# A change to a kernel

A Trainium2 kernel in raw Bass. Each change is traced through the code before it is run; then its result is given, and at the end why.

## The inputs

From the reference program:

~~~python
D_MODEL = 1024
BATCH = 1
SEQ = 256
DEPTH = 2
GRID_W = 64
ROPE_THETA = 10000.0
EPS = 1e-6
Q_BLOCK = 128
MLA_HEADS = 8
MLA_Q_LORA = 256
MLA_KV_LORA = 128
MLA_NOPE = 64
MLA_ROPE = 32
MLA_V = 64
MLA_QK = MLA_NOPE + MLA_ROPE
GQA_HEADS = 8
GQA_KV_HEADS = 2
GQA_HEAD_DIM = 64
POOL_WINDOWS = (2, 4, 8, 16)
POOL_GROUPS = 4
POOL_GROUP = 128
POOL_WIDTH = POOL_GROUPS * POOL_GROUP
N_BRANCH = 3
MLA_OUT = MLA_HEADS * MLA_V
GQA_OUT = GQA_HEADS * GQA_HEAD_DIM
D_FF = 2816
CONV_W = 3
IN_SIZES = (MLA_Q_LORA, MLA_KV_LORA, MLA_ROPE,
            GQA_HEADS * GQA_HEAD_DIM, GQA_KV_HEADS * GQA_HEAD_DIM, GQA_KV_HEADS * GQA_HEAD_DIM,
            POOL_WIDTH, N_BRANCH * D_MODEL)
IN_WIDTH = (MLA_Q_LORA + MLA_KV_LORA + MLA_ROPE
            + (GQA_HEADS + 2 * GQA_KV_HEADS) * GQA_HEAD_DIM
            + POOL_WIDTH + N_BRANCH * D_MODEL)
PLE_DIM = 256
HEAD_DIM = 64
DIFF_HEADS = 4
DSA_HEADS = 8
IDX_HEADS = 8
IDX_DIM = 64
TOPK_MAX = 256
N_GROUPS = 4
D_EXPERT = 256
def setup_inputs(seed=0):
    out = dict(first_inputs(seed))
    for name, value in second_inputs(seed + 1).items():
        if name != "x":
            out[name + "_2"] = value
    return out
def setup_inputs(seed=0):
    import zlib
    import numpy as np
    out = dict(_drawn_inputs(seed))
    spreads = {}
    factors = {'mla_q_norm_g': 2.944,
     'mla_q_head_g': 2.921,
     'mla_k_head_g': 2.713,
     'gqa_q_head_g': 3.018,
     'gqa_k_head_g': 2.96,
     'ffn_conv_b': 2.801,
     'diff_subln_g_2': 8.0,
     'ln1_g_2': 2.866,
     'ln1_b_2': 2.937,
     'b_route_group_2': 8.0,
     'b_route_expert_2': 8.0,
     'ln2_g_2': 3.539,
     'ln2_b_2': 3.038}
    for name, (base, spread) in spreads.items():
        noise = np.random.default_rng([zlib.crc32(name.encode()), seed]).standard_normal(out[name].shape)
        drawn = base * np.exp(spread * noise) if base else spread * noise
        out[name] = __import__('jax').numpy.asarray(drawn.astype(out[name].dtype))
    for name, factor in factors.items():
        out[name] = (out[name] * factor).astype(out[name].dtype)
    return out
~~~

## The kernel

This version passes the check below. Parts that the changes do not touch are left out, as marked.

~~~python
from contextlib import ExitStack
import numpy as np
import concourse.bass as bass
from concourse import mybir
F32 = mybir.dt.float32
F32R = mybir.dt.float32r
I32 = mybir.dt.int32
ACT = mybir.ActivationFunctionType
ALU = mybir.AluOpType
AX_X = mybir.AxisListType.X
P = 128
S = 256
T = S // P
D = 1024
KD = D // P
DEPTH = 2
EPS = 1e-6
LN_EPS = 1e-5
MLA_H, MLA_QL, MLA_KVL, NOPE, ROPE, MLA_V = 8, 256, 128, 64, 32, 64
MLA_QK = NOPE + ROPE
GQA_H, GQA_KV, HD = 8, 2, 64
POOL_WINDOWS = (2, 4, 8, 16)
POOL_G = 4
D_FF = 2816
FF_STEPS = D_FF // S
# ... lines 26 to 33 left out
ROT = HD // 4
# ... lines 35 to 47 left out
def later(value, i, per):
    return value if i is None else i * per + value
# ... lines 50 to 61 left out
        self.eng, self.done, self.n, self.i, self.per = eng, done, 0, None, 0
# ... lines 63 to 66 left out
    def enter(self, i, per):
        self.i, self.per, self.n0 = i, per, self.n
# ... lines 69 to 75 left out
        self.filled_s, self.drained_s, self.use = filled, drained, {}
        for name, lot in order:
            self.use[name] = (lot, count[lot])
            count[lot] += 1
    def claim(self, pe, name, i=None, per=0):
        self.wait_before(pe, name, i, per)
        return self.use[name][0]
    def filled(self, name):
        return self.filled_s[self.use[name][0]]
    def drained(self, name):
        return self.drained_s[self.use[name][0]]
    def wait_filled(self, eng, name, i=None, per=0):
        lot, n = self.use[name]
        eng.wait_ge(self.filled_s[lot], later(n + 1, i, per))
        return lot
    def wait_before(self, eng, name, i=None, per=0):
        lot, n = self.use[name]
        if n:
            eng.wait_ge(self.drained_s[lot], later(n, i, per))
    def wait_drained(self, eng, name, i=None, per=0):
        lot, n = self.use[name]
        eng.wait_ge(self.drained_s[lot], later(n + 1, i, per))
class Stream:
    def __init__(self, K, L, names, widths, ends, loads, turn, free_after, wide_from=None, fourth=None,
                 by_pool=()):
        self.K, self.L, self.names, self.width, self.ends = K, L, names, widths, ends
        self.turn_chunks, self.turn_used, self.turn_lots = turn
        self.free_after, self.fourth = free_after, fourth
        self.at = {n: j for j, n in enumerate(names) if n}
        self.loads = loads
        self.landed, self.ready, self.used, self.before = {}, {}, {}, {}
        self.raw_slot, self.raw_free = {}, {}
        slot, last, ready, used = [0] * (RING + 1), [None] * RING, 0, 0
# ... lines 109 to 136 left out
    def wait_used(self, eng, name, i=None):
        if name in self.ends:
            lot = self.L.use[self.ends[name]][0]
            self.L.wait_filled(eng, self.ends[name], i, self.turn_lots[lot])
        else:
            eng.wait_ge(self.K.sig["chunk_used"], later(self.used[name], i, self.turn_used))
    def may_load(self, sp, name, i=None):
# ... lines 144 to 146 left out
        K, r, n = self.K, self.slot(name), self.columns(name)
# ... lines 148 to 154 left out
    def split_lo(self, dve, name, i=None):
        K, r, n = self.K, self.slot(name), self.columns(name)
        dve.wait_ge(K.sig["hi_ready"], later(self.ready[name], i, self.turn_chunks))
        dve.tensor_tensor(K.lo[:, r, 0:n], self.raw(name)[:, 0:n], K.hi[:, r, 0:n].bitcast(F32),
                          ALU.subtract).then_inc(K.sig["lo_ready"], 1)
    def hi_to(self, act, name, n=0):
        while self.next_hi <= min(self.at[name] + n, len(self.names) - 1):
            if self.names[self.next_hi]:
                self.split_hi(act, self.names[self.next_hi])
            self.next_hi += 1
    def lo_to(self, dve, name, n=0):
        while self.next_lo <= min(self.at[name] + n, len(self.names) - 1):
            chunk = self.names[self.next_lo]
            if chunk and chunk not in self.by_pool:
                self.lo_in_order(dve, chunk, self.names[self.next_lo - 1] in self.by_pool)
            self.next_lo += 1
# ... lines 171 to 178 left out
        K, r = self.K, self.slot(name)
        pe.wait_ge(K.sig["lo_ready"], later(self.ready[name], i, self.turn_chunks))
        return K.hi[:, r, :], K.lo[:, r, :]
    def done(self, last, name):
        if name not in self.ends:
            last.then_inc(self.K.sig["chunk_used"], 1)
# ... lines 185 to 188 left out
class Core:
    def __init__(self, nc, ctx, A):
        self.nc, self.A = nc, A
        self.sig = Signals(nc, ctx)
# ... lines 193 to 198 left out
        self.ident = self.tile("ident", [P, P])
        self.rope = self.tile("rope", [P, T, 96])
        self.stat = self.tile("stat", [P, 256])
        self.floor = self.base
        self.ps = [ctx.enter_context(nc.psum_tensor(f"lot{n}", [P, 2, 512], F32)) for n in range(4)]
        self.landed = [self.sig[f"landed{r}"] for r in range(RING + 1)]
        self.filled = [self.sig[f"filled{n}"] for n in range(6)]
        self.drained = [self.sig[f"drained{n}"] for n in range(6)]
# ... lines 207 to 211 left out
    def over(self, name, shape, offset, dtype=F32):
        return self.nc.alloc_sbuf_tensor_at(name, shape, dtype, offset=offset)
def token_product(K, ST, pe, out, xT, name, start, stop, k0, kn, n, tiles=range(T), c0=0, cn=None, i=None):
    w = [v[:, 0:kn * n].rearrange("p (k c) -> p k c", k=kn) for v in ST.parts(pe, name, i)]
    cn = n if cn is None else cn
    for t in tiles:
        for k in range(kn):
            last = mm3(pe, out(t), [v[:, k0 + k, t * P:(t + 1) * P] for v in xT],
                       [v[:, k, c0:c0 + cn] for v in w], start and k == 0, stop and k == kn - 1)
    return last
def project(K, L, ST, pe, name, chunks, n, xT, kn=4, turned=()):
    lot = L.claim(pe, name)
    for c, chunk in enumerate(chunks):
        for half in turned[c:c + 1] if len(chunks) > 1 else turned:
            L.wait_drained(pe, half)
        last = token_product(K, ST, pe, lambda t: K.ps[lot][:, t, 0:n], xT, chunk, c == 0, c == len(chunks) - 1,
                             c * kn, kn, n)
        ST.done(last, chunk)
    last.then_inc(L.filled(name), 1)
def transpose_x(K, L, pe, src, names, normed=None):
    for half, name in enumerate(names):
        if normed is not None:
            pe.wait_ge(normed, half + 1)
        lot = L.claim(pe, name)
        dst = K.ps[lot][:, :, :].rearrange("p a b -> p (a b)").rearrange("p (k s) -> p k s", k=4)
        for kk in range(4):
            for t in range(T):
                last = pe.transpose(dst[:, kk, t * P:(t + 1) * P],
                                    src[:, t, (4 * half + kk) * P:(4 * half + kk + 1) * P], K.ident[:, :])
        last.then_inc(L.filled(name), 1)
def flat(ap):
    return ap.rearrange("p a b -> p (a b)")
def act_hi(K, L, act, name, dst, src=None):
    lot = L.wait_filled(act, name)
    act.activation(dst, flat(K.ps[lot][:, :, :]) if src is None else src(lot), ACT.Copy)\
       .then_inc(K.sig[f"hi_{name}"], 1)
def dve_lo(K, L, dve, name, dst, hi, src=None):
    lot = L.use[name][0]
    dve.wait_ge(K.sig[f"hi_{name}"], 1)
    dve.tensor_tensor(dst, flat(K.ps[lot][:, :, :]) if src is None else src(lot), hi.bitcast(F32),
                      ALU.subtract).then_inc(L.drained(name), 1)
class Attention:
    def __init__(self, K, L, tag, units, q, k, v, scale, p, pt, mask=None, out=None, norms=None):
        self.K, self.L, self.tag, self.units = K, L, tag, units
        self.norms = norms
        self.q, self.k, self.v, self.scale, self.mask = q, k, v, scale, mask
# ... lines 258 to 260 left out
    def lots(tag, units, then=None, begun=False, out=3):
        order = [] if begun else [(f"{tag}S0", 0), (f"{tag}S1", 1)]
# ... lines 263 to 270 left out
    def scores(self, pe, u):
        lot = self.L.claim(pe, f"{self.tag}S{u}")
# ... lines 273 to 278 left out
        last.then_inc(self.L.filled(f"{self.tag}S{u}"), 1)
    def pe(self, pe, then=None, begun=False):
        K, L, tag = self.K, self.L, self.tag
# ... lines 282 to 284 left out
        for u in range(self.units):
# ... lines 286 to 291 left out
            self.pe_turn(pe, u).then_inc(L.filled(f"{tag}T{u}"), 1)
            L.wait_drained(pe, f"{tag}T{u}")
            L.claim(pe, f"{tag}O{u}")
            self.pe_out(pe, u).then_inc(L.filled(f"{tag}O{u}"), 1)
    def turn_probs(self, pe, u):
        pe.wait_ge(self.K.sig[f"{self.tag}_probs"], u + 1)
        self.L.claim(pe, f"{self.tag}T{u}")
        self.pe_turn(pe, u).then_inc(self.L.filled(f"{self.tag}T{u}"), 1)
    def outputs(self, pe, u):
        self.L.wait_drained(pe, f"{self.tag}T{u}")
        self.L.claim(pe, f"{self.tag}O{u}")
        self.pe_out(pe, u).then_inc(self.L.filled(f"{self.tag}O{u}"), 1)
    def turned(self, act, u, last_out=None):
# ... lines 305 to 308 left out
    def normalise(self, dve, link, u):
        K = self.K
        sums = K.stat[:, 200:208].rearrange("p (b n) -> p b n", b=2)
        inv = K.stat[:, 220:224]
# ... lines 313 to 319 left out
        self.weigh(dve, link, u, inv).then_inc(K.sig[f"{self.tag}_probs"], 1)
# ... lines 321 to 337 left out
    def copy_turned(self, act):
        src, dst = (a.rearrange("p (h c q) -> p h c q", h=2, c=T)
# ... lines 340 to 358 left out
    def weigh(self, dve, link, u, inv):
        p = self.p[:, u % 2, :].rearrange("p (h t k) -> p h t k", h=2, t=T)
        inv = inv.rearrange("p (h t) -> p h t", h=2).unsqueeze(3).to_broadcast([P, 2, T, S])
# ... lines 362 to 364 left out
    def exps(self, act, u, last_turned=None):
        K, L, tag = self.K, self.L, self.tag
        sums = K.stat[:, 200:208].rearrange("p (b n) -> p b n", b=2)
# ... lines 368 to 371 left out
        lot = L.use[f"{tag}S{u}"][0]
        p = self.p[:, u % 2, :].rearrange("p (n k) -> p n k", n=4)
        s = p if self.mask is not None else flat(K.ps[lot][:, :, :]).rearrange("p (n k) -> p n k", n=4)
        for n in range(4):
            k = self.keys[n % T]
            last = act.activation(p[:, n, 0:k], s[:, n, 0:k], ACT.Exp, bias=neg[:, u % 2, n:n + 1],
                                  scale=self.norms(u)[:, n // T, n % T:n % T + 1] if self.norms is not None else
# ... lines 379 to 381 left out
    def act(self, act, then=None, begun=False):
        K, L, tag = self.K, self.L, self.tag
        def turned(u):
# ... lines 385 to 401 left out
    def maxima(self, dve, link, u, last_turned=None):
        K, L, tag = self.K, self.L, self.tag
        neg = K.stat[:, 208:216].rearrange("p (b n) -> p b n", b=2)
        top = K.stat[:, 216:220]
        lot = L.wait_filled(dve, f"{tag}S{u}")
# ... lines 407 to 431 left out
    def dve(self, dve, link, then=None, begun=False):
        K, L, tag = self.K, self.L, self.tag
        sums = K.stat[:, 200:208].rearrange("p (b n) -> p b n", b=2)
        inv = K.stat[:, 220:224]
        def normalise(u):
# ... lines 437 to 443 left out
            self.weigh(dve, link, u, inv).then_inc(K.sig[f"{tag}_probs"], 1)
# ... lines 445 to 456 left out
def ffn_chunks(steps):
    names = ["G0", "U0", None]
    for e in range(1, steps):
        names += [f"G{e}", f"U{e}", f"D{e - 1}"]
    return names + [f"D{steps - 1}"]
def ffn_ends(steps):
    return {f"U{e}": f"H{e}" for e in range(steps)} | {f"D{e}": f"Y{e}t1" for e in range(steps)}
def ffn_lots(steps):
# ... lines 465 to 471 stand in the diff
    with eng.Fori(0, turns) as i:
        if enter:
            enter(i)
        step(1, i)
        step(2, i)
    if leave:
        leave(turns)
# ... lines 479 to 496 left out
def ffn_pe(K, L, ST, pe, steps, xT, h):
    def hidden(e, i=None):
        lot = L.claim(pe, f"H{e}", i, 1)
# ... lines 500 to 506 left out
        last.then_inc(L.filled(f"H{e}"), 1)
    def down(e, i=None):
        pe.wait_ge(K.sig["h_lo"], later(e + 1, i, 2))
        for t in range(T):
# ... lines 511 to 515 left out
                               [v[:, k, n * 512:(n + 1) * 512] for v in w], k == 0, k == T - 1)
            last.then_inc(L.filled(f"Y{e}t{t}"), 1)
    hidden(0)
    def step(e, i):
        hidden(e + 1, i)
# ... lines 521 to 527 stand in the diff
    def step(e, i):
        first(e, i)
        ST.split_hi(act, f"U{e + 1}", i)
        second(e, i)
        ST.split_hi(act, f"D{e}", i)
        high(e, i)
        if e + 2 < steps:
# ... lines 535 to 545 stand in the diff
           .then_inc(K.sig["h_lo"], 1)
    def sums(e, i):
        for t in range(T):
            L.wait_filled(dve, f"Y{e}t{t}", i, 2)
            L.wait_before(dve, f"Y{e}t{t}", i, 2)
            add(e, i, t).then_inc(L.drained(f"Y{e}t{t}"), 1)
    def step(e, i):
        first(e, i)
        ST.split_lo(dve, f"U{e + 1}", i)
        second(e, i)
        if e > 0:
            sums(e - 1, i)
        ST.split_lo(dve, f"D{e}", i)
        low(e, i)
        if e + 2 < steps:
# ... lines 561 to 581 stand in the diff
    stats = K.stat[:, 176:200].rearrange("p (t c n) -> p t c n", t=T, c=2)
    for t in range(T):
        last = dve.bn_stats(stats[:, t, c, :], K.x[:, t, c * 512:(c + 1) * 512])
    link(last)
def moments(K, dve, link):
    stats = K.stat[:, 176:200].rearrange("p (t c n) -> p t c n", t=T, c=2)
    both = K.stat[:, 226:230].rearrange("p (t n) -> p t n", t=T)
    for t in range(T):
        last = dve.bn_aggr(both[:, t, :], stats[:, t, :, :])
    link(last)
    return both[:, :, 0:1], both[:, :, 1:2]
def root_act(K, act, tag):
    act.activation(K.stat[:, 232:233], K.ident[:, 0:1], ACT.Sqrt).then_inc(K.sig["table_in"], 1)
    act.wait_ge(K.sig[f"{tag}_var"], 1)
    act.activation(K.stat[:, 2:4], K.stat[:, 0:2], ACT.Sqrt).then_inc(K.sig[f"{tag}_root"], 1)
def rms_dve(K, dve, link, tag, out, gain):
    mean, var = moments(K, dve, link)
    inv = K.stat[:, 0:T].unsqueeze(2)
    link(dve.tensor_tensor(inv, mean, mean, ALU.mult))
    link(dve.tensor_tensor(inv, inv, var, ALU.add))
    dve.tensor_scalar(inv, inv, EPS, None, ALU.add).then_inc(K.sig[f"{tag}_var"], 1)
    dve.wait_ge(K.sig[f"{tag}_root"], 1)
    link(dve.reciprocal(K.stat[:, 0:T], K.stat[:, 2:4]))
    dve.wait_ge(K.sig[f"{tag}_gain"], 16)
    for h in range(2):
        for t in range(T):
            c = slice(h * 512, (h + 1) * 512)
# ... lines 609 to 614 stand in the diff
    if len(ap.shape) == 3:
        return ap.unsqueeze(3).to_broadcast([P, T, h, d])
    return ap.unsqueeze(1).unsqueeze(1).to_broadcast([P, T, h, d])
def rotate(dve, link, x, half, cos, sin, tmp, h):
    x1, x2 = x[:, :, :, 0:half], x[:, :, :, half:2 * half]
# ... lines 620 to 629 left out
class OneTiles:
    def __init__(self, K):
        K.base = K.floor
        o = {}
        def tile(name, shape, dtype=F32):
            o[name] = K.base
            return K.tile("one_" + name, shape, dtype)
        def over(name, shape, at, dtype=F32, off=0):
            return K.over("one_" + name, shape, o[at] + off, dtype)
        KB = 1024
        self.hT_hi = tile("hT_hi", [P, KD, S], F32R)
        self.hT_lo = tile("hT_lo", [P, KD, S], F32R)
        self.mT_hi = over("mT_hi", [P, 4, S], "hT_lo", F32R)
        self.mT_lo = over("mT_lo", [P, 4, S], "hT_lo", F32R, 4 * KB)
        self.gates = tile("gates", [P, T, 3 * D])
        self.gain = over("gain", [P, D], "gates")
        self.lat = tile("lat", [P, T, C_POOL])
        self.q = tile("q", [P, T, MLA_H * MLA_QK])
        self.kv = tile("kv", [P, T, MLA_H * (NOPE + MLA_V)])
        self.k = tile("k", [P, T, MLA_H * MLA_QK])
        self.mqT = tile("mqT", [P, MLA_H, S])
        self.mkT = tile("mkT", [P, MLA_H, S])
        self.gqT = tile("gqT", [P, GQA_H // 2, S])
        self.gkT = tile("gkT", [P, GQA_KV, S])
# ... lines 654 to 657 left out
        self.tmp = tile("tmp", [P, T, D])
# ... lines 659 to 667 left out
        self.h_hi = over("h_hi", [P, 2, 2, S], "p", F32R)
        self.h_lo = over("h_lo", [P, 2, 2, S], "p", F32R, 4 * KB)
        self.pt = tile("pt", [P, D])
        self.colrows = over("colrows", [P, 2, P], "pt")
        self.conv = over("conv", [P, 2, 2, S], "tmp")
        self.rows = tile("rows", [P, 704])
        self.cols = tile("cols", [P, 2, 92])
def block_one(K, M, layer):
    nc, A, sig, st = K.nc, K.A, K.sig, K.stat
    names = ONE_CHUNKS + ffn_chunks(FF_STEPS)
    order = [("xT0", 0), ("xT1", 1), ("lat", 2), ("gkv", 3), ("gq", 0), ("cT", 1), ("q0", 2), ("q1", 3), ("kv0", 0),
             ("kv1", 1), ("pool", 2), ("cols", 3), ("g4", 0), ("mix", 1), ("g5", 2), ("py", 3), ("g2", 0), ("gqT", 1),
             ("gkT", 2), ("g3", 3), ("gaS0", 0), ("gaS1", 1)]
    order += [(f"g{g}t{t}", 5) for g in (0, 1) for t in range(T)]
    order += [(f"b{b}{c}t{t}", 5) for b in "pg" for c in range(2) for t in range(T)]
# ... lines 683 to 690 stand in the diff
                by_pool=())
    K.h = M.conv[:, 1, :, :]
    hT = (M.hT_hi, M.hT_lo)
    group = GQA_H // GQA_KV
    ga = Attention(K, L, "ga", GQA_H // 2,
# ... lines 696 to 699 left out
                   scale=HD ** -0.5, p=M.p, pt=M.pt, out=(M.gT_hi, M.gT_lo),
                   norms=lambda u: st[:, 16:36].rearrange("p (t h) -> p h t", t=T)[:, 2 * u:2 * u + 2, :])
    ma = Attention(K, L, "ma", MLA_H // 2,
# ... lines 703 to 705 left out
                   scale=MLA_QK ** -0.5, p=M.p, pt=M.pt, out=(M.mT_hi, M.mT_lo),
                   norms=lambda u: st[:, 80:96].rearrange("p (t h) -> p h t", t=T)[:, 2 * u:2 * u + 2, :])
    merged = M.tmp
# ... lines 709 to 742 left out
    with nc.Block() as block:
        @block.sync
        def _(sp):
            sp.dma_start(M.gain[:, :], A["attn_norm_g"][layer].partition_broadcast(P)).then_inc(sig["n1_gain"], 16)
            for name in ONE_CHUNKS:
                ST.may_load(sp, name)
                src = source(name)
                sp.dma_start(ST.raw(name)[:, 0:ST.columns(name)].rearrange("p (k c) -> p k c", k=src.shape[1]),
                             src).then_inc(ST.arrived(name), 16)
                if name == "gkv":
# ... lines 753 to 756 left out
                          .then_inc(sig["rows"], 16)
                        c += n
                    for r0, r1, c, src in ((0, 44, 0, A["ffn_conv_w"][layer][0]), (44, 88, 0, A["ffn_conv_w"][layer][1]),
                                           (88, 92, 0, A["pool_scale"][layer]), (0, 44, 1, A["ffn_conv_w"][layer][2]),
# ... lines 761 to 767 stand in the diff
        def _(pe):
            transpose_x(K, L, pe, M.tmp, ("xT0", "xT1"), sig["n1_normed"])
            project(K, L, ST, pe, "lat", ("lat0", "lat1"), LATENT, hT, turned=("xT0", "xT1"))
            project(K, L, ST, pe, "gkv", ("gkv",), 2 * GQA_KV * HD, hT, kn=KD)
            project(K, L, ST, pe, "gq", ("gq0", "gq1"), 512, hT)
            pe.wait_ge(sig["lat_normed"], 1)
            lot = L.claim(pe, "cT")
# ... lines 775 to 778 left out
            last.then_inc(L.filled("cT"), 1)
            L.wait_drained(pe, "cT")
            cT = (M.cT_hi, M.cT_lo)
            for name, chunk, n, k0, kn in (("q", "uq", MLA_H * MLA_QK, 0, 2), ("kv", "ukv", MLA_H * 2 * HD, 2, 1)):
                for t in range(T):
                    lot = L.claim(pe, f"{name}{t}")
                    for bank in range(2):
                        c0, cn = bank * 512, min(512, n - bank * 512)
                        last = token_product(K, ST, pe, lambda t: K.ps[lot][:, bank, 0:cn], cT, chunk, True, True,
                                             k0, kn, n, tiles=(t,), c0=c0, cn=cn)
                    last.then_inc(L.filled(f"{name}{t}"), 1)
# ... lines 790 to 793 left out
            pe.transpose(K.ps[lot][:, 1, 0:88], M.colrows[0:88, 1, :], K.ident[0:88, 0:88])\
              .then_inc(L.filled("cols"), 1)
# ... lines 796 to 804 left out
            last.then_inc(L.filled("mix"), 1)
# ... lines 806 to 813 left out
            last.then_inc(L.filled("py"), 1)
            project(K, L, ST, pe, "g2", ("g2a", "g2b"), 512, hT)
            def turn(name, src, pairs):
# ... lines 817 to 821 left out
                last.then_inc(L.filled(name), 1)
            def turn_heads(name, src, half):
# ... lines 824 to 830 left out
                last.then_inc(L.filled(f"{name}{half}"), 1)
            def gate_half(g, t, c):
# ... lines 833 to 837 left out
                if c == 1:
                    last.then_inc(L.filled(f"g{g}t{t}"), 1)
                elif t == 1:
                    ST.done(last, chunk)
            def branch_tile(name, t, xT):
                L.claim(pe, f"{name}t{t}")
                token_product(K, ST, pe, lambda t: K.ps[3][:, 1, :], xT, name, True, True, 0, 4, 512, tiles=(t,))\
                    .then_inc(L.filled(f"{name}t{t}"), 1)
# ... lines 846 to 857 left out
            L.wait_drained(pe, "py")
# ... lines 859 to 881 left out
            branch_tile("bp0", 0, oTp)
            ga.outputs(pe, 3)
            turn_heads("mkT", M.k, 1)
            branch_tile("bp0", 1, oTp)
# ... lines 886 to 889 left out
            branch_tile("bp1", 0, oTp)
            ma.outputs(pe, 0)
            branch_tile("bp1", 1, oTp)
# ... lines 893 to 895 left out
            branch_tile("bg0", 0, gT)
            ma.outputs(pe, 1)
            branch_tile("bg0", 1, gT)
            ma.turn_probs(pe, 2)
            branch_tile("bg1", 0, gT)
            ma.outputs(pe, 2)
            ma.turn_probs(pe, 3)
# ... lines 903 to 920 stand in the diff
            def sigmoid(g):
                lot = L.wait_filled(act, f"g{g}")
                act.activation(M.gates[:, :, g * 512:(g + 1) * 512], K.ps[lot][:, :, :], ACT.Sigmoid)\
                   .then_inc(L.drained(f"g{g}"), 1)
            def root(name, cols):
                act.wait_ge(sig[f"{name}_var"], 1)
                act.activation(st[:, cols], st[:, cols], ACT.Sqrt).then_inc(sig[f"{name}_root"], 1)
            def take(name, dst, part=None, rows=P):
                lot = L.wait_filled(act, name)
                src = flat(K.ps[lot][:, :, :])[0:rows, :] if part is None else part(K.ps[lot])
                act.activation(dst, src, ACT.Copy).then_inc(L.drained(name), 1)
# ... lines 932 to 936 left out
            L.wait_drained(act, "lat")
# ... lines 938 to 966 left out
            L.wait_drained(act, "cols")
            lot = L.wait_filled(act, "py")
            for g in range(POOL_G):
                last = act.activation(M.oTp_hi[:, g, :], flat(K.ps[lot][:, :, :])[:, g * S:(g + 1) * S], ACT.Copy,
                                      scale=M.cols[:, 0, 88 + g:89 + g])
# ... lines 972 to 1005 left out
            for u, after in enumerate(("bg0", "bg1", "bm0", None)):
                if u < 3:
                    ma.exps(act, u + 1, "gaT3" if u == 0 else None)
                ma.turned(act, u, "gaO3" if u == 0 else None)
                if u < 3:
                    ma.act_out(act, u)
                if after:
                    ST.hi_to(act, after)
# ... lines 1014 to 1027 stand in the diff
                    act.wait_ge(sig["h_lo"], later(e, i, 2))
                lot = L.wait_filled(act, f"H{e}", i, 1)
                for b in range(2):
                    for f in range(2):
                        at = 22 * b + f + 2 * true_step(e, i)
                        last = act.activation(M.conv[:, b, f, :], K.ps[lot][:, b, f * S:(f + 1) * S], ACT.Identity,
                                              scale=M.cols[:, 0, bass.ds(44 + at, 1)],
                                              bias=M.cols[:, 1, bass.ds(44 + at, 1)])
                last.then_inc(sig["middle"], 1)
# ... lines 1037 to 1044 stand in the diff
            def take(name, dst, part=None, rows=P):
                lot = L.wait_filled(dve, name)
                src = flat(K.ps[lot][:, :, :])[0:rows, :] if part is None else part(K.ps[lot])
                dve.tensor_copy(dst, src).then_inc(L.drained(name), 1)
            def mul(out, a, b):
                return dve.tensor_tensor(out, a, b, ALU.mult)
# ... lines 1051 to 1109 left out
            lot = L.wait_filled(dve, "cols")
            dve.tensor_copy(M.cols[:, :, 0:88], K.ps[lot][:, :, 0:88])
            dve.tensor_copy(M.cols[:, 0, 88:92], K.ps[lot][:, 0, 88:92]).then_inc(L.drained("cols"), 1)
# ... lines 1113 to 1144 left out
            last.then_inc(L.drained("py"), 1)
# ... lines 1146 to 1151 left out
            def branch_tile(name, b, c, t):
                L.wait_filled(dve, f"{name}{c}t{t}")
                gate = M.gates[:, t, b * D + c * 512:b * D + (c + 1) * 512]
                out = merged[:, t, c * 512:(c + 1) * 512]
                if name == "bp":
                    mul(out, K.ps[3][:, 1, :], gate).then_inc(L.drained(f"{name}{c}t{t}"), 1)
                    return
                mul(gate, K.ps[3][:, 1, :], gate).then_inc(L.drained(f"{name}{c}t{t}"), 1)
# ... lines 1160 to 1200 left out
            ST.lo_to(dve, "bg1")
            branch_tile("bg", 1, 0, 1)
            ma.normalise(dve, link, 3)
            branch_tile("bg", 1, 1, 0)
            ma.dve_out(dve, 2)
            ST.lo_to(dve, "bm0")
# ... lines 1207 to 1235 stand in the diff
                dve.wait_ge(sig["middle"], later(e + 1, i, 2))
                for tap in (0, 2):
                    for b in range(2):
                        for f in range(2):
                            at = 22 * b + f + 2 * true_step(e, i)
                            u, c = K.ps[lot][:, b, f * S:(f + 1) * S], M.conv[:, b, f, :]
                            src, dst = (u[:, 0:S - 1], c[:, 1:S]) if tap == 0 else (u[:, 1:S], c[:, 0:S - 1])
                            w = M.cols[:, tap // 2, bass.ds(at, 1)]
                            last = dve.scalar_tensor_tensor(dst, src, w, dst, ALU.mult, ALU.add)
                    if tap == 0:
                        link(last)
                last.then_inc(L.drained(f"H{e}"), 1)
            def product(e, i):
                dve.wait_ge(sig["silu"], later(e + 1, i, 2))
                dve.tensor_tensor(K.h, M.conv[:, 0, :, :], K.h, ALU.mult).then_inc(sig["h_full"], 1)
# ... lines 1251 to 1258 stand in the diff
TWO_CHUNKS = ["iq0", "iq1", "ik", "dq0", "dq1", "dk0", "dk1", "sq0", "sq1", "sk0", "sk1", "dv0", "dv1", "sv0", "sv1",
              "g0a", "g0b", "g1a", "g1b", "g2a", "g2b", "g3a", "g3b", "bs0", "bs1", "bd0", "bd1",
              "wo00", "wo01", "wo10", "wo11", "route", "pg00", "pg01", "pg10", "pg11", "wple"]
N_ROUTE = N_G + N_E
TWO_WIDTHS = {"ik": KD * (HD + IDX_H), "route": KD * N_ROUTE}
TWO_ENDS = {"ik": "ik", "wo01": "wo0", "wo11": "wo1", "route": "rt", "pg01": "pg0", "pg11": "pg1", "wple": "pl1"}
# ... lines 1265 to 1267 left out
class TwoTiles:
    def __init__(self, K):
        K.base = K.floor
# ... lines 1271 to 1274 left out
        def over(name, shape, at, dtype=F32, off=0):
            return K.over("two_" + name, shape, o[at] + off, dtype)
        KB = 1024
        self.rot = tile("rot", [P, T, ROT])
        self.causal = tile("causal", [P, T, S])
        self.hT_hi = tile("hT_hi", [P, KD, S], F32R)
        self.hT_lo = tile("hT_lo", [P, KD, S], F32R)
# ... lines 1282 to 1286 left out
        self.gates = tile("gates", [P, T, 2 * D])
# ... lines 1288 to 1299 left out
        self.tmp = tile("tmp", [P, T, D])
# ... lines 1301 to 1316 left out
        self.bias = tile("bias", [P, T, S])
        self.act = over("act", [P, 2, D_E], "score")
        self.h_hi = over("h_hi", [P, 2, P], "work", F32R)
        self.h_lo = over("h_lo", [P, 2, P], "work", F32R, KB)
# ... lines 1321 to 1335 left out
        self.over = tile("over", [P, 2], I32)
        self.pos = tile("pos", [P, T], I32)
        self.inv = tile("inv", [P, ROT // 2])
        self.ang = tile("ang", [P, 4, T, ROT // 2])
def rotation_tables(K, M):
    nc, A, sig, st = K.nc, K.A, K.sig, K.stat
# ... lines 1342 to 1346 left out
    with nc.Block() as block:
        @block.sync
        def _(sp):
            with nc.allow_non_contiguous_dma(reason="256 positions, one a partition and tile"):
                sp.dma_start(M.pos[:, :], A["positions_2"][0].rearrange("(t p) -> p t", p=P)).then_inc(sig["tables"], 16)
            sp.dma_start(M.inv[:, :], A["c_inv_freq"][0].partition_broadcast(P)).then_inc(sig["tables"], 16)
# ... lines 1353 to 1378 left out
class DiffAttention(Attention):
    def pe_turn(self, pe, u):
        K, L = self.K, self.L
# ... lines 1382 to 1388 left out
        K = self.K
# ... lines 1390 to 1395 left out
    def copy_turned(self, act):
        src, dst = (a.rearrange("p (h c q) -> p h c q", h=1, c=T) for a in (self.K.ps[2][:, 0, :], self.pt[:, 0:T * S]))
# ... lines 1398 to 1423 left out
def window_lots(tag):
    order = []
# ... lines 1426 to 1432 left out
class Windows:
    def __init__(self, K, M, L, ST, source):
        self.K, self.M, self.L, self.ST, self.source = K, M, L, ST, source
# ... lines 1436 to 1441 left out
        ST = self.ST
# ... lines 1443 to 1446 left out
    def hidden(self, pe, tag, e, bank, i):
        K, M, ST = self.K, self.M, self.ST
# ... lines 1449 to 1453 left out
        if bank:
            last.then_inc(self.L.filled(f"H{e}{tag}"), 1)
# ... lines 1456 to 1461 left out
    def pe(self, pe, tag, i):
        K, M, L, ST = self.K, self.M, self.L, self.ST
        for e in range(E_G):
            more = e + 1 < E_G or tag == "a"
            if more:
                if e + 1 == E_G:
                    pe.wait_ge(K.sig["xw_hi"], later(2, i, 1))
                    pe.wait_ge(K.sig["xw_lo"], later(2, i, 1))
# ... lines 1470 to 1475 left out
            last.then_inc(L.filled(f"T{e}{tag}"), 1)
# ... lines 1477 to 1489 left out
            if tag != "b" and 1 <= e <= T:
                pe.wait_ge(K.sig["back"], later(1 + (tag == "z"), i, 1))
                self.give_back(pe, f"S{e - 1}{tag}", e - 1, i)
        last.then_inc(L.filled(f"Y{tag}"), 1)
    def give_back(self, pe, name, t, i):
        lot = self.L.claim(pe, name, i, WINDOW_TURN[2][self.L.use[name][0]])
# ... lines 1496 to 1498 left out
        last.then_inc(self.L.filled(name), 1)
    def act(self, act, tag, i):
        K, M, L, ST = self.K, self.M, self.L, self.ST
# ... lines 1502 to 1522 left out
        K, M, L, ST = self.K, self.M, self.L, self.ST
# ... lines 1524 to 1548 left out
    def add(self, dve, name, t, i):
        lot = self.L.wait_filled(dve, name, i, WINDOW_TURN[2][self.L.use[name][0]])
        x = self.K.x[:, t, :]
        dve.tensor_tensor(x, flat(self.K.ps[lot][:, :, :]), x, ALU.add).then_inc(self.L.drained(name), 1)
def norm_dve(K, dve, link, tag, g, b):
    mean, var = moments(K, dve, link)
    inv = K.stat[:, 0:T].unsqueeze(2)
# ... lines 1556 to 1570 left out
    nc, A, sig, st = K.nc, K.A, K.sig, K.stat
    names = TWO_CHUNKS + ["G0a", "U0a"] + window_chunks("a") + window_chunks("z") + \
        ["G0b", "U0b"] + window_chunks("b")
    order = [("xT0", 0), ("xT1", 1), ("iq", 2), ("ik", 3), ("dq", 0), ("dk", 1), ("sq", 2), ("iqT", 3), ("ikT", 0),
             ("sk", 1), ("I0", 2), ("I1", 3), ("I2", 2), ("I3", 3), ("dv", 0), ("sv", 1), ("g0", 2), ("g1", 3),
             ("dqT", 0), ("dkT", 1), ("sqT", 2), ("skT", 3), ("g2", 0), ("g3", 1)]
# ... lines 1577 to 1582 left out
    L = Lots(order, K.filled, K.drained)
    ST = Stream(K, L, names, TWO_WIDTHS, TWO_ENDS | window_ends("a") | window_ends("z") | window_ends("b"),
                {"route": 2}, WINDOW_TURN, {"G1a": ["G0a"], "U1a": ["H0a"], "D0a": ["H0a", "xg2"]}, "G0a", M.fourth,
                by_pool=("bs0", "bs1", "bd0"))
    hT = (M.hT_hi, M.hT_lo)
    merged = M.tmp
# ... lines 1589 to 2134 left out
                dve.tensor_copy(M.weight[:, 0:E_G], K.ps[lot][:, 1, 0:E_G]).then_inc(L.drained("turned"), 1)
# ... lines 2136 to 2182 left out
    inv = (np.float32(10000.0) ** (-np.arange(n, dtype=np.float32) / np.float32(n))).astype(np.float32)
# ... lines 2184 to 2197 left out
    inv = (1.0 / (np.float32(500000.0) ** (np.arange(0, ROT, 2, dtype=np.float32) / np.float32(ROT))))
# ... lines 2199 to 2208 left out
        K = Core(nc, ctx, A)
# ... lines 2210 to 2242 left out
~~~

## The check

Each version is built for the chip and then run in the instruction-level simulator with its race detector on. The run must end, and the outputs must be finite and agree with the reference within bounds. A version can fail by a data race, a semaphore race, a deadlock, NaN or inf, wrong values, a read of memory that it has not written, or a refusal by the build. The simulator fills memory that was never written with NaN and refuses most reads of bytes that still belong to an earlier tile.

## Change 1, to the kernel above

~~~diff
--- before.py
+++ after.py
@@ -465,7 +465,7 @@
     order = [("H0", 0)]
     for e in range(1, steps):
         order += [(f"H{e}", e % 2), (f"Y{e - 1}t0", 2), (f"Y{e - 1}t1", 3)]
-    return order + [(f"Y{steps - 1}t0", 2), (f"Y{steps - 1}t1", 3)]
+    return order + [(f"Y{steps - 1}t0", steps % 2), (f"Y{steps - 1}t1", (steps - 1) % 2)]
 def ffn_walk(eng, steps, step, enter=None, leave=None):
     turns = (steps - 3) // 2
     step(0, None)
@@ -521,7 +521,7 @@
         down(e, i)
     ffn_walk(pe, steps, step)
     down(steps - 1)
-def ffn_act(K, L, ST, act, steps, first, second, wait_full, h_hi):
+def ffn_act(K, L, ST, act, steps, first, second, wait_full, h_hi, tail):
     def high(e, i):
         wait_full(e, i)
         act.activation(h_hi[:, e % 2, :, :], K.h[:, :, :], ACT.Copy).then_inc(K.sig["h_hi"], 1)
@@ -535,11 +535,10 @@
             ST.split_hi(act, f"G{e + 2}", i)
     ffn_walk(act, steps, step)
     e = steps - 1
-    first(e, None)
-    second(e, None)
     ST.split_hi(act, f"D{e}")
+    tail()
     high(e, None)
-def ffn_dve(K, L, ST, dve, steps, first, second, add, h, enter, leave):
+def ffn_dve(K, L, ST, dve, steps, first, second, add, h, enter, leave, tail):
     def low(e, i):
         dve.wait_ge(K.sig["h_hi"], later(e + 1, i, 2))
         dve.tensor_tensor(h[1][:, e % 2, :, :], K.h[:, :, :], h[0][:, e % 2, :, :].bitcast(F32), ALU.subtract)\
@@ -561,21 +560,26 @@
             ST.split_lo(dve, f"G{e + 2}", i)
     ffn_walk(dve, steps, step, enter, leave)
     e = steps - 1
-    first(e, None)
-    second(e, None)
-    sums(e - 1, None)
-    ST.split_lo(dve, f"D{e}")
-    low(e, None)
-    sums(e, None)
+    tail()
+    for t in range(T):
+        L.wait_filled(dve, f"Y{e - 1}t{t}")
+        L.wait_before(dve, f"Y{e - 1}t{t}")
+        add(e - 1, None, t).then_inc(L.drained(f"Y{e - 1}t{t}"), 1)
+        if t == 0:
+            low(e, None)
+    for t in range(T):
+        L.wait_filled(dve, f"Y{e}t{t}")
+        L.wait_drained(dve, f"Y{e - 1}t{t}")
+        add(e, None, t).then_inc(L.drained(f"Y{e}t{t}"), 1)
     for t in range(T):
         L.wait_drained(dve, f"Y{e}t{t}")
 ONE_CHUNKS = ["lat0", "lat1", "gkv", "gq0", "gq1", "uq", "ukv", "pool0", "pool1", "g4a", "g4b", "window",
               "g5a", "g5b", "pool_w", "g2a", "g2b", "g3a", "g3b", "g0a", "g0b", "g1a", "g1b",
-              "bp0", "bp1", "bg0", "bg1", "bm0", "bm1", "wo00", "wo01", "wo10", "wo11"]
+              "bp0", "bp1", "bg0", "bg1", "bm0", "bm1", "wo00", "wo10", "wo01", "wo11"]
 ONE_WIDTHS = {"lat0": 4 * LATENT, "lat1": 4 * LATENT, "uq": 2 * MLA_H * MLA_QK, "ukv": MLA_H * (NOPE + MLA_V),
               "pool_w": POOL_G * P}
 ONE_ENDS = {"lat1": "lat", "gkv": "gkv", "gq1": "gq", "pool1": "pool", "uq": "q1", "ukv": "kv1", "window": "mix",
-            "pool_w": "py", "wo01": "wo0", "wo11": "wo1"}
+            "pool_w": "py", "wo11": "wot1"}
 ONE_ENDS |= {f"g{g}b": f"g{g}" for g in (4, 5, 2, 3)} | {f"g{g}b": f"g{g}t1" for g in (0, 1)}
 ONE_ENDS |= {f"b{b}{c}": f"b{b}{c}t1" for b in "pg" for c in range(2)} | {f"bm{c}": f"bm{c}" for c in range(2)}
 def half_moments(K, dve, link, c):
@@ -609,6 +613,38 @@
             last = dve.scalar_tensor_tensor(out[:, t, c], K.x[:, t, c], K.stat[:, t:t + 1], gain[:, c],
                                             ALU.mult, ALU.mult)
         last.then_inc(K.sig[f"{tag}_normed"], 1)
+def root_act_of(K, act, tag, t):
+    act.wait_ge(K.sig[f"{tag}_var"], t + 1)
+    act.activation(K.stat[:, 2 + t:3 + t], K.stat[:, t:t + 1], ACT.Sqrt).then_inc(K.sig[f"{tag}_root"], 1)
+def moments_of(K, dve, link, t):
+    both = K.stat[:, 226:230].rearrange("p (t n) -> p t n", t=T)
+    link(dve.bn_aggr(both[:, t, :], K.stat[:, 176:200].rearrange("p (t c n) -> p t c n", t=T, c=2)[:, t, :, :]))
+    return both[:, t, 0:1], both[:, t, 1:2]
+def stats_of(K, dve, t, c):
+    stats = K.stat[:, 176:200].rearrange("p (t c n) -> p t c n", t=T, c=2)
+    return dve.bn_stats(stats[:, t, c, :], K.x[:, t, c * 512:(c + 1) * 512])
+def rms_dve_of(K, dve, link, tag, t, out, gain):
+    mean, var = moments_of(K, dve, link, t)
+    inv = K.stat[:, t:t + 1]
+    link(dve.scalar_tensor_tensor(inv, mean, mean, var, ALU.mult, ALU.add))
+    dve.tensor_scalar(inv, inv, EPS, None, ALU.add).then_inc(K.sig[f"{tag}_var"], 1)
+    dve.wait_ge(K.sig[f"{tag}_root"], t + 1)
+    link(dve.reciprocal(inv, K.stat[:, 2 + t:3 + t]))
+    dve.wait_ge(K.sig[f"{tag}_gain"], 16)
+    for h in range(2):
+        c = slice(h * 512, (h + 1) * 512)
+        dve.scalar_tensor_tensor(out[:, t, c], K.x[:, t, c], inv, gain[:, c], ALU.mult, ALU.mult)\
+           .then_inc(K.sig[f"{tag}_normed"], 1)
+def transpose_tile(K, L, pe, src, name, t, normed):
+    lot = L.claim(pe, name)
+    dst = flat(K.ps[lot][:, :, :])
+    for k in range(KD):
+        if k % 4 == 0:
+            pe.wait_ge(normed, 2 * t + k // 4 + 1)
+        last = pe.transpose(dst[:, k * P:(k + 1) * P], src[:, t, k * P:(k + 1) * P], K.ident[:, :])
+    last.then_inc(L.filled(name), 1)
+def by_feature(K, lot):
+    return flat(K.ps[lot][:, :, :]).rearrange("p (k s) -> p k s", k=KD)
 def heads(ap, h):
     return ap.rearrange("p t (h d) -> p t h d", h=h)
 def over_heads(ap, h, d):
@@ -683,8 +719,7 @@
     order += [("gaT0", 2), ("mqT0", 2), ("gaT1", 2), ("mkT0", 2), ("gaT2", 2), ("mqT1", 2), ("gaT3", 2), ("mkT1", 2)]
     order += [("gaS2", 0), ("gaS3", 1), ("maS0", 0), ("maS1", 1)] + [(f"gaO{u}", 4) for u in range(GQA_H // 2)]
     order += Attention.lots("ma", MLA_H // 2, begun=True, out=4)
-    order += [("bm0", 1), ("bm1", 2), ("mT0", 3), ("mT1", 0), ("wo0", 1), ("wo1", 2),
-              ("fT0", 3), ("fT1", 0)]
+    order += [("bm0", 0), ("bm1", 1), ("mT0", 2), ("wot0", 3), ("wot1", 0), ("mT1", 1), ("fTt0", 2), ("fTt1", 1)]
     order += ffn_lots(FF_STEPS)
     L = Lots(order, K.filled, K.drained)
     ST = Stream(K, L, names, ONE_WIDTHS, ONE_ENDS | ffn_ends(FF_STEPS), {}, FFN_TURN, {},
@@ -761,7 +796,7 @@
                                            (44, 88, 1, A["ffn_conv_b"][layer])):
                         sp.dma_start(M.colrows[r0:r1, c, :], src.rearrange("(r p) -> r p", p=P))\
                           .then_inc(sig["colrows"], 16)
-            sp.wait_ge(sig["merged"], 2)
+            sp.wait_ge(sig["merged"], 4)
             sp.dma_start(M.gain[:, :], A["ffn_norm_g"][layer].partition_broadcast(P)).then_inc(sig["n2_gain"], 16)
             ffn_load(K, ST, sp, FF_STEPS, ff_source)
         @block.tensor
@@ -903,18 +938,46 @@
             branch_tile("bg1", 1, gT)
             ma.outputs(pe, 3)
             L.wait_drained(pe, "maO3")
-            for c in range(2):
-                lot = L.claim(pe, f"bm{c}")
-                token_product(K, ST, pe, lambda t: K.ps[lot][:, t, :], (M.mT_hi, M.mT_lo), f"bm{c}", True, True, 0, 4, 512)\
-                    .then_inc(L.filled(f"bm{c}"), 1)
+            def branch_m(c, t):
+                if t == 0:
+                    L.claim(pe, f"bm{c}")
+                token_product(K, ST, pe, lambda t: K.ps[c][:, t, :], (M.mT_hi, M.mT_lo), f"bm{c}", True, True, 0, 4, 512,
+                              tiles=(t,)).then_inc(sig["bm_tile"], 1)
+            def turn_merged(c):
+                lot = L.claim(pe, f"mT{c}")
+                d = flat(K.ps[lot][:, :, :]).rearrange("p (k s) -> p k s", k=4)
+                for t in range(T):
+                    pe.wait_ge(sig["merged"], 2 * c + t + 1)
+                    for k in range(4):
+                        last = pe.transpose(d[:, k, t * P:(t + 1) * P],
+                                            merged[:, t, (4 * c + k) * P:(4 * c + k + 1) * P], K.ident[:, :])
+                last.then_inc(L.filled(f"mT{c}"), 1)
+            def out_part(c, k, t):
+                return token_product(K, ST, pe, lambda t: K.ps[(3, 0)[t]][:, c, :], hT, f"wo{c}{k}", k == 0, k == 1,
+                                     4 * k, 4, 512, tiles=(t,))
+            branch_m(0, 0)
+            branch_m(0, 1)
+            branch_m(1, 0)
+            turn_merged(0)
+            branch_m(1, 1)
             L.wait_drained(pe, "bg1t1")
-            transpose_x(K, L, pe, merged, ("mT0", "mT1"), sig["merged"])
-            for c in range(2):
-                project(K, L, ST, pe, f"wo{c}", (f"wo{c}0", f"wo{c}1"), 512, hT,
-                        turned=("mT0", "mT1") if c == 0 else ())
-            transpose_x(K, L, pe, M.tmp, ("fT0", "fT1"), sig["n2_normed"])
-            for n in ("fT0", "fT1"):
-                L.wait_drained(pe, n)
+            L.claim(pe, "wot0")
+            L.claim(pe, "wot1")
+            L.wait_drained(pe, "mT0")
+            out_part(0, 0, 0)
+            ST.done(out_part(0, 0, 1), "wo00")
+            turn_merged(1)
+            out_part(1, 0, 0)
+            ST.done(out_part(1, 0, 1), "wo10")
+            L.wait_drained(pe, "mT1")
+            out_part(0, 1, 0)
+            out_part(1, 1, 0).then_inc(L.filled("wot0"), 1)
+            ST.done(out_part(0, 1, 1), "wo01")
+            out_part(1, 1, 1).then_inc(L.filled("wot1"), 1)
+            for t in range(T):
+                transpose_tile(K, L, pe, M.tmp, f"fTt{t}", t, sig["n2_normed"])
+            for t in range(T):
+                L.wait_drained(pe, f"fTt{t}")
             ffn_pe(K, L, ST, pe, FF_STEPS, hT, (M.h_hi, M.h_lo))
         @block.scalar
         def _(act):
@@ -1014,14 +1077,18 @@
             act.activation(M.gates[:, :, 0:D], M.gates[:, :, 0:D], ACT.Sigmoid).then_inc(sig["late_gates"], 1)
             ST.hi_to(act, "bm1")
             ma.act_out(act, 3)
-            ST.hi_to(act, "wo01")
+            ST.hi_to(act, "wo00")
             act_hi(K, L, act, "mT0", flat(M.hT_hi[:, 0:4, :]))
+            ST.hi_to(act, "wo10")
             act_hi(K, L, act, "mT1", flat(M.hT_hi[:, 4:8, :]))
             ST.hi_to(act, "wo11")
+            ST.hi_to(act, "G0")
+            act.activation(st[:, 232:233], K.ident[:, 0:1], ACT.Sqrt)
+            root_act_of(K, act, "n2", 0)
             ST.hi_to(act, "U0")
-            root_act(K, act, "n2")
-            act_hi(K, L, act, "fT0", flat(M.hT_hi[:, 0:4, :]))
-            act_hi(K, L, act, "fT1", flat(M.hT_hi[:, 4:8, :]))
+            act_hi(K, L, act, "fTt0", M.hT_hi[:, :, 0:P], lambda lot: by_feature(K, lot))
+            root_act_of(K, act, "n2", 1)
+            act_hi(K, L, act, "fTt1", M.hT_hi[:, :, P:S], lambda lot: by_feature(K, lot))
             ST.hi_to(act, "G1")
             def middle_tap(e, i):
                 if e or i is not None:
@@ -1037,8 +1104,25 @@
             def silu(e, i):
                 L.wait_drained(act, f"H{e}", i, 1)
                 act.activation(M.conv[:, 0, :, :], M.conv[:, 0, :, :], ACT.Silu).then_inc(sig["silu"], 1)
+            def last_step():
+                e = FF_STEPS - 1
+                lot = L.use[f"H{e}"][0]
+                act.wait_ge(sig["h_lo"], e)
+                for b in range(2):
+                    if b == 0:
+                        ST.wait_used(act, f"G{e}")
+                    else:
+                        L.wait_filled(act, f"H{e}")
+                    for f in range(2):
+                        at = 22 * b + f + 2 * e
+                        last = act.activation(M.conv[:, b, f, :], K.ps[lot][:, b, f * S:(f + 1) * S], ACT.Identity,
+                                              scale=M.cols[:, 0, 44 + at:45 + at], bias=M.cols[:, 1, 44 + at:45 + at])
+                    last.then_inc(sig["last_middle"], 1)
+                    if b == 0:
+                        act.wait_ge(sig["last_taps"], 1)
+                        act.activation(M.conv[:, 0, :, :], M.conv[:, 0, :, :], ACT.Silu).then_inc(sig["silu"], 1)
             ffn_act(K, L, ST, act, FF_STEPS, middle_tap, silu,
-                    lambda e, i: act.wait_ge(sig["h_full"], later(e + 1, i, 2)), M.h_hi)
+                    lambda e, i: act.wait_ge(sig["h_full"], later(e + 1, i, 2)), M.h_hi, last_step)
         @block.vector
         def _(dve):
             link = Chain(dve, sig["dve_chain"])
@@ -1207,29 +1291,45 @@
             branch_tile("bg", 1, 1, 1)
             dve.wait_ge(sig["late_gates"], 1)
             ma.dve_out(dve, 3)
-            for c in range(2):
-                ST.lo_to(dve, f"bm{c}", 1)
-                lot = L.wait_filled(dve, f"bm{c}")
-                gate = M.gates[:, :, c * 512:(c + 1) * 512]
-                mul(gate, K.ps[lot][:, :, :], gate).then_inc(L.drained(f"bm{c}"), 1)
-                L.wait_drained(dve, f"bm{c}")
-                dve.tensor_tensor(merged[:, :, c * 512:(c + 1) * 512], merged[:, :, c * 512:(c + 1) * 512], gate, ALU.add)\
-                    .then_inc(sig["merged"], 1)
+            ST.lo_to(dve, "bm1")
+            def merge_m(c, t):
+                dve.wait_ge(sig["bm_tile"], 2 * c + t + 1)
+                gate = M.gates[:, t, c * 512:(c + 1) * 512]
+                out = merged[:, t, c * 512:(c + 1) * 512]
+                ins = mul(gate, K.ps[c][:, t, :], gate)
+                if t == 0:
+                    link(ins)
+                else:
+                    ins.then_inc(L.drained(f"bm{c}"), 1)
+                    L.wait_drained(dve, f"bm{c}")
+                dve.tensor_tensor(out, out, gate, ALU.add).then_inc(sig["merged"], 1)
+            merge_m(0, 0)
+            merge_m(0, 1)
+            ST.lo_to(dve, "wo00")
+            merge_m(1, 0)
             dve_lo(K, L, dve, "mT0", flat(M.hT_lo[:, 0:4, :]), flat(M.hT_hi[:, 0:4, :]))
+            merge_m(1, 1)
+            ST.lo_to(dve, "wo10")
             dve_lo(K, L, dve, "mT1", flat(M.hT_lo[:, 4:8, :]), flat(M.hT_hi[:, 4:8, :]))
             ST.lo_to(dve, "wo11")
-            for c in range(2):
-                lot = L.wait_filled(dve, f"wo{c}")
-                x = K.x[:, :, c * 512:(c + 1) * 512]
-                dve.tensor_tensor(x, x, K.ps[lot][:, :, :], ALU.add).then_inc(L.drained(f"wo{c}"), 1)
-                L.wait_drained(dve, f"wo{c}")
-                half_moments(K, dve, link, c)
-                if c == 0:
-                    ST.lo_to(dve, "G0")
-            rms_dve(K, dve, link, "n2", M.tmp, M.gain)
-            dve_lo(K, L, dve, "fT0", flat(M.hT_lo[:, 0:4, :]), flat(M.hT_hi[:, 0:4, :]))
-            dve_lo(K, L, dve, "fT1", flat(M.hT_lo[:, 4:8, :]), flat(M.hT_hi[:, 4:8, :]))
+            ST.lo_to(dve, "G0")
+            def add_out(t):
+                lot = L.wait_filled(dve, f"wot{t}")
+                dve.tensor_tensor(K.x[:, t, :], K.x[:, t, :], flat(K.ps[lot][:, :, :]), ALU.add)\
+                   .then_inc(L.drained(f"wot{t}"), 1)
+                L.wait_drained(dve, f"wot{t}")
+                stats_of(K, dve, t, 0)
+                link(stats_of(K, dve, t, 1))
+            def low_tile(t):
+                dve_lo(K, L, dve, f"fTt{t}", M.hT_lo[:, :, t * P:(t + 1) * P], M.hT_hi[:, :, t * P:(t + 1) * P],
+                       lambda lot: by_feature(K, lot))
+            add_out(0)
+            rms_dve_of(K, dve, link, "n2", 0, M.tmp, M.gain)
+            add_out(1)
+            low_tile(0)
+            rms_dve_of(K, dve, link, "n2", 1, M.tmp, M.gain)
             ST.lo_to(dve, "U0")
+            low_tile(1)
             ST.lo_to(dve, "G1")
             def outer_taps(e, i):
                 lot = L.use[f"H{e}"][0]
@@ -1251,8 +1351,29 @@
             def add(e, i, t):
                 return dve.tensor_tensor(K.x[:, t, :], K.x[:, t, :],
                                          flat(K.ps[L.use[f"Y{e}t{t}"][0]][:, :, :]), ALU.add)
+            def last_step():
+                e = FF_STEPS - 1
+                lot = L.use[f"H{e}"][0]
+                for b in range(2):
+                    dve.wait_ge(sig["last_middle"], b + 1)
+                    for tap in (0, 2):
+                        for f in range(2):
+                            at = 22 * b + f + 2 * e
+                            u, c = K.ps[lot][:, b, f * S:(f + 1) * S], M.conv[:, b, f, :]
+                            src, dst = (u[:, 0:S - 1], c[:, 1:S]) if tap == 0 else (u[:, 1:S], c[:, 0:S - 1])
+                            last = dve.scalar_tensor_tensor(dst, src, M.cols[:, tap // 2, at:at + 1], dst, ALU.mult, ALU.add)
+                        if tap == 0:
+                            link(last)
+                    if b == 0:
+                        last.then_inc(sig["last_taps"], 1)
+                        ST.split_lo(dve, f"D{e}")
+                    else:
+                        last.then_inc(L.drained(f"H{e}"), 1)
+                L.wait_drained(dve, f"H{e}")
+                dve.wait_ge(sig["silu"], e + 1)
+                dve.tensor_tensor(K.h, M.conv[:, 0, :, :], K.h, ALU.mult).then_inc(sig["h_full"], 1)
             ffn_dve(K, L, ST, dve, FF_STEPS, outer_taps, product, add, (M.h_hi, M.h_lo),
-                    lambda i: link.enter(i, 2), link.leave)
+                    lambda i: link.enter(i, 2), link.leave, last_step)
         @block.gpsimd
         def _(pool):
             ST.lo_by_pool(pool)
~~~

### Trace

1. The diff in order:
- `ffn_lots`: `Y10t0` moves to lot 1 and `Y10t1` to lot 0 (`FF_STEPS` is 11).
- `ffn_act`, `ffn_dve`: the last step goes to `tail()`; the last sums are split per tile and `low` moves between them.
- `ONE_CHUNKS`, `ONE_ENDS`: order `wo00, wo10, wo01, wo11`; `wo01` loses its end and `wo11` ends on `wot1`.
- New per-tile helpers: `root_act_of`, `moments_of`, `stats_of`, `rms_dve_of`, `transpose_tile`, `by_feature`.
- `order`: `bm0` 0, `bm1` 1, `mT0` 2, `wot0` 3, `wot1` 0, `mT1` 1, `fTt0` 2, `fTt1` 1.
- SP: waits for `merged` at 4 instead of 2.
- PE: `branch_m`, `turn_merged`, `out_part`; new semaphore `bm_tile`.
- ACT: per-tile roots, reordered splits, and `last_step` with `last_middle` and `last_taps`.
- DVE: `merge_m`, `add_out`, `low_tile`, `last_step`.

2. FFN lots. `H9` is in lot 1 and `H10` in lot 0, so `Y10t0` follows `H9` and `Y10t1` follows `H10`. DVE gives `L.drained(f"H{e}")` for `H10` in the `b == 1` arm of its `last_step`. Does the sum into `K.x` keep its order now that the lots differ? `add(e, None, t)` is preceded by `L.wait_drained(dve, f"Y{e - 1}t{t}")`, which names the previous write of the same tile. The order holds.

3. FFN tail buffers. `h_hi[:, 0]` for e=10 was last read by `down(8)`. `high(10)` waits for `h_full` 11, which DVE raises after `sums(8)` in step 9, and `sums(8)` waits for both Y8 fills. The moved `low(10)` is later still on DVE. ACT may overwrite `M.conv` only after `h_lo` 10, meaning `low(9)` has finished: `act.wait_ge(sig["h_lo"], e)`.

4. The gate half of `H10`. ACT reads bank 0 after `ST.wait_used(act, f"G{e}")`. `G10` is not in `ffn_ends`, so the wait is on `chunk_used`. The Trainium skill's TensorE page states that matmuls complete in program order, so a count raised by the last G product covers that bank. The body of `hidden` is left out, so the position of `done` for G is not visible. While ACT and then DVE use bank 0, PE may be writing bank 1, which is a different bank.

5. DVE/ACT handshake in the tail. ACT: middle b=0 (`last_middle` 1), waits `last_taps` 1, SiLU, middle b=1 (`last_middle` 2). DVE: waits 1, does both taps, raises `last_taps`, splits D10, waits 2. No cycle lies in these waits. `silu` reaches 11 and the product follows `wait_drained` of `H10`.

6. Chunks `wo*`. PE calls `ST.done` for `wo00`, `wo10`, `wo01` in the new list order, and the last product with `wo11` increments `filled("wot1")`, which matches the new end. `wot0` is given on the last t=0 product. Tile 0 uses `K.ps[3]` and tile 1 uses `K.ps[0]`, with c as the bank; each accumulation group has its own bank. `L.wait_drained(pe, "bg1t1")` guards the aliased `K.ps[3][:, 1, :]`.

7. The `bm` lots. The removed lines were `.then_inc(L.filled(f"bm{c}"), 1)` on PE and `lot = L.wait_filled(dve, f"bm{c}")` on DVE. The new product is `tiles=(t,)).then_inc(sig["bm_tile"], 1)`. DVE waits for `2 * c + t + 1`: 1, 2, 3, 4 for (0,0), (0,1), (1,0), (1,1), the same order as PE issues. That data handshake is right, and `L.drained(f"bm{c}")` still gets one increment at t=1.

8. Does anything still increment `filled` for `bm0` and `bm1`? `order` still lists `("bm0", 0), ("bm1", 1)`, and `Lots` counts each entry: `self.use[name] = (lot, count[lot])`, `count[lot] += 1`. `wait_filled` asks for `n + 1` on `filled_s[lot]`. Let `bm1` have index b in lot 1. Before it, `filled[1]` is b. `mT1` is next in lot 1, index b+1, so its wait needs b+2. PE raises `filled[1]` once in `turn_merged(1)`: `last.then_inc(L.filled(f"mT{c}"), 1)`. That gives b+1. No printed instruction supplies the missing one; `bm_tile` is another semaphore, and the diff removes the only `bm` fill.

9. Follow that on the machine. ACT runs `act_hi(K, L, act, "mT1", ...)`, whose first line is `L.wait_filled(act, name)`: `filled[1]` at b+1 against b+2. ACT stays there, so `hi_mT1` is never raised. DVE waits for it in `dve_lo(..., "mT1", ...)`, so `drained("mT1")` is not raised. PE has issued `out_part(1, 0, 1)` and waits at `L.wait_drained(pe, "mT1")`. The next increment of `filled[1]` would be `fTt1`, which PE issues after that wait. This is a closed cycle on every schedule.

10. Lot 0 has the same shortage: `wot1` would be awaited by DVE in `add_out(1)` one short. `ONE_ENDS` also keeps `{f"bm{c}": f"bm{c}"}`, so `wait_used` for `bm0` waits for `filled[0]` at its index plus 1, which only the `wot1` fill would bring. ACT's refill of that ring slot may therefore stall even earlier; `RING` and `split_hi` are partly left out, so which wait stops first stays open. Each of them is a hang.

11. Anything earlier that would fail otherwise? `mT0` in lot 2 claims after the attention turn there, and its count is intact. `merge_m` touches bank t of `K.ps[c]` after that tile's product finished, while PE writes the other bank or another lot. Between `mul` and the add of one tile, `link` at t=0 and `L.wait_drained(dve, f"bm{c}")` at t=1 wait for completion. `drained` for `bm1` comes before PE's `mT1` claim, so no early overwrite of lot 1 is found.

12. Remaining places. `n2_normed` rises twice per tile and `transpose_tile` waits for 1, 2 and then 3, 4. `n2_var` and `n2_root` are counted per tile. The gain wait stands before its use. SP waits for `merged` 4, which the four `merge_m` calls supply.

13. Weighing: the data orders followed above hold, but the fill count of lots 0 and 1 is one short from `bm` on. That shortage is certain on every schedule and leaves ACT, DVE and PE waiting on one another at `mT1`, if a ring wait has not already stopped ACT. The forecast is a deadlock.

Verdict before the run: it deadlocks (chance of passing: 4 in 100).

### Result

The version failed with a data race.

~~~text
RaceCondition: Single-core race (core 0)
WRITE(one_hT_lo_57) without proper synchronization with prior op READ(one_mT_hi_58) which is PE instruction #890, but this WRITE is only synchronized with PE instructions through #888.
Prior Instruction I-1589 :  PE Matmult out=[dt.float32@lot1_set+512:[[1024, 128], [1, 512]]] in=[dt.float32r@w_lo_51_set+2048:[[6144, 128], [1, 512]], dt.float32r@one_mT_hi_58_set+128:[[1024, 128], [1, 128]]] start_tensor_calc=False stop_tensor_calc=False tile_size=(128, 128) tile_position=(0, 0) 
Current Instruction I-3247 : DVE TensorTensor wait:S[hi_mT0]>=1 out=[dt.float32r@one_hT_lo_57_set:[[2048, 128], [1, 1024]]] in=[dt.float32@lot2_set:[[1024, 128], [1, 1024]], dt.float32@one_hT_hi_56_set:[[2048, 128], [1, 1024]]] op=AluOpType.subtract  update:S[drained2]++1
~~~

## Trying a fix

DVE I-3247 writes `hT_lo[:, 0:4, :]`, where `mT_hi` lies. PE instruction #890, which writes `lot1` at 512 from `mT_hi` at 128, is in `branch_m(1, 1)`. The change puts `dve_lo` of `mT0` before `merge_m(1, 1)`: DVE then knows only `bm_tile` 3 and the `mT0` transposes, both ahead of that product. A repair can make DVE wait for the last `bm1` product; moving `merge_m(1, 1)` up reuses its wait, and PE issues that product without needing `drained("mT0")`. `mT1` already stands after it. Behind the race, step 8's shortage also holds: `bm0` and `bm1` stay in `order` but fill nothing. The second tile of each must raise `filled`, which serves `wait_used` too; `bm_tile` then counts only first tiles.

~~~diff
--- before.py
+++ after.py
@@ -943,5 +943,5 @@
                     L.claim(pe, f"bm{c}")
                 token_product(K, ST, pe, lambda t: K.ps[c][:, t, :], (M.mT_hi, M.mT_lo), f"bm{c}", True, True, 0, 4, 512,
-                              tiles=(t,)).then_inc(sig["bm_tile"], 1)
+                              tiles=(t,)).then_inc(L.filled(f"bm{c}") if t else sig["bm_tile"], 1)
             def turn_merged(c):
                 lot = L.claim(pe, f"mT{c}")
@@ -1294,5 +1294,8 @@
             ST.lo_to(dve, "bm1")
             def merge_m(c, t):
-                dve.wait_ge(sig["bm_tile"], 2 * c + t + 1)
+                if t == 0:
+                    dve.wait_ge(sig["bm_tile"], c + 1)
+                else:
+                    L.wait_filled(dve, f"bm{c}")
                 gate = M.gates[:, t, c * 512:(c + 1) * 512]
                 out = merged[:, t, c * 512:(c + 1) * 512]
@@ -1308,6 +1311,6 @@
             ST.lo_to(dve, "wo00")
             merge_m(1, 0)
+            merge_m(1, 1)
             dve_lo(K, L, dve, "mT0", flat(M.hT_lo[:, 0:4, :]), flat(M.hT_hi[:, 0:4, :]))
-            merge_m(1, 1)
             ST.lo_to(dve, "wo10")
             dve_lo(K, L, dve, "mT1", flat(M.hT_lo[:, 4:8, :]), flat(M.hT_hi[:, 4:8, :]))
~~~

DVE now waits for the `bm1` fill, raised by the last reader of `mT_hi` and `mT_lo`, before it writes `hT_lo`. Lots 0 and 1 get one fill and one drain for each listed use, so `mT1` and `wot1` find their counts. PE reaches `branch_m(1, 1)` without needing that low part, so no cycle appears. The remaining risk is a second fault in the reordered FFN tail or in left-out ring waits; a pass is more likely than not. Chance of passing: 73 in 100.

The patched version passed the check.

The run confirms the three hunks together, not on a chip; none was run alone, so it does not by itself prove the hang that the missing `bm` fills would cause. The patch cures the race. It gives up the overlap of `dve_lo` for `mT0` with `branch_m(1, 1)`, and both steps of `merge_m(1, 1)` now precede that write. A bare `L.wait_filled(dve, "bm1")` before that `dve_lo`, with `merge_m(1, 1)` left after it, would also cover the read; it was not run.

## Why change 1 failed

The deciding rule, from the code and the message, is that a write on one engine needs a wait that covers every earlier read of its bytes by another engine. The earlier kernel issued both `bm` products before `transpose_x`, so the fill of `mT0` followed them; the Trainium skill's TensorE page says matmuls complete in program order. The skill's architecture page calls unsynchronised access by two engines a real hazard, so a chip could compute wrong sums (not run).

The trace in hindsight. Step 11 asked whether anything fails earlier, but looked for early overwrites only in PSUM lots: "no early overwrite of lot 1 is found". No step asked which bytes `dve_lo` for `mT0` writes. `self.mT_hi = over("mT_hi", [P, 4, S], "hT_lo", F32R)` was printed, and so was `turn_merged(0)` ahead of `branch_m(1, 1)`. Step 13's "the data orders followed above hold" therefore passed over the one that the message names.

Steps 8 and 9 hold by the code: no printed instruction increments `filled` for `bm0` and `bm1`, so ACT would stop at `mT1` one short, unless a ring wait in the left-out lines stopped it sooner. That hang was never reached in a run. Calling it first was wrong: `mT0` is in lot 2 with an intact count, and its `dve_lo` needs nothing that follows ACT's wait for `mT1`. The message shows that the earlier stall which step 10 left open did not prevent the DVE write. The patched version has neither fault: `L.filled(f"bm{c}") if t` restores each fill, and `merge_m(1, 1)` stands before the write.

To carry over. When a change moves a write, or the step it waits for, relative to other work, look up in the tile class which buffers overlay the destination, and check that the writer is ordered after every earlier reader of those bytes; here a transpose moved ahead of the last product. After finding a certain hang, still check what runs before it.
